# Convolution, RWKV and attention trunk with a two-direction chunked scan

A Trainium2 kernel in Tile, and a series of changes to it. Each change is traced through the code, then its result is given.

The trunk runs convolution layers, an RWKV layer and an attention layer on 768 tokens of width 1024, with activations kept as 128-partition tiles. In `rwkv_scan` the generators `feats`, `grams`, `values`, `inverse`, `inverse64`, `place`, `scan` and `centre` each emit their instructions step by step. `side(p)` lays the steps of the side generators out over 72 slots while `scan(p, d, GS[p])` runs for both directions. Inside `tc.manual_schedule` the tensor, vector, scalar and gpsimd instructions keep the order in which the code emits them, and semaphores are generated from the accesses to each tile. Tags with few buffers, such as `aux` with two PSUM slots and `Vr` and `osq` with one SBUF slot, hand a slot on only after every access of the tile that holds it.

## The inputs

The reference program's inputs, by name, type and shape:

~~~text
x: float32 [1, 512, 1024]
c: float32 [1, 1024]
ctx: float32 [1, 256, 1024]
c_ctx: float32 [1024]
norm_g: float32 [4, 1024]
mod_w: float32 [4, 1024, 3072]
mod_b: float32 [4, 3072]
conv_w_in: float32 [2, 1024, 3072]
conv_dw: float32 [2, 31, 1024]
conv_db: float32 [2, 1024]
conv_ln_g: float32 [2, 1024]
conv_ln_b: float32 [2, 1024]
conv_w_out: float32 [2, 1024, 1024]
rwkv_mu: float32 [1, 6, 1024]
rwkv_w_r: float32 [1, 1024, 1024]
rwkv_w_k: float32 [1, 1024, 1024]
rwkv_w_v: float32 [1, 1024, 1024]
rwkv_w_g: float32 [1, 1024, 1024]
rwkv_w0: float32 [1, 2, 1024]
rwkv_w1: float32 [1, 2, 1024, 64]
rwkv_w2: float32 [1, 2, 64, 1024]
rwkv_a0: float32 [1, 2, 1024]
rwkv_a1: float32 [1, 2, 1024, 64]
rwkv_a2: float32 [1, 2, 64, 1024]
rwkv_k_k: float32 [1, 1024]
rwkv_k_a: float32 [1, 1024]
rwkv_r_k: float32 [1, 16, 64]
rwkv_ln_g: float32 [1, 1024]
rwkv_ln_b: float32 [1, 1024]
rwkv_w_o: float32 [1, 1024, 1024]
attn_w_in: float32 [1, 1024, 6144]
attn_q_g: float32 [1, 128]
attn_k_g: float32 [1, 128]
attn_w_out: float32 [1, 2048, 1024]
final_g: float32 [1024]
~~~

## The kernel

This version passes the check below. Parts that the changes do not touch are left out, as marked.

~~~python
from contextlib import ExitStack
import numpy as np
import concourse.bass as bass
import concourse.tile as tile
from concourse import mybir
F32 = mybir.dt.float32
F32R = mybir.dt.float32r
AF = mybir.ActivationFunctionType
ALU = mybir.AluOpType
AX = mybir.AxisListType
PSUM = bass.MemoryType.PSUM
DRAM = bass.MemoryType.DRAM
D = 1024
P = 128
NT = D // P
CTX = 256
SEQ = 512
TOK = CTX + SEQ
CW = 31
PAD = CW // 2
DEPTH = 4
C_ID, C_ONE, C_BLK, C_TRI, C_MASK, C_END = 0, 128, 256, 384, 512, 640
def shape_constants():
# ... lines 24 to 30 left out
    c[:, C_MASK:C_MASK + P] = np.tile(m, (2, 1))
# ... lines 32 to 41 left out
class Trunk:
    def __init__(self, tc, I, out, upto=DEPTH, dumps=None):
        self.tc, self.nc, self.I, self.out = tc, tc.nc, I, out
        self.upto, self.dumps = upto, dumps or {}
    marks = None
    def mark(self, label):
        if self.marks is not None:
            self.marks.append((int(self.nc.get_next_instruction_name()[2:]), label))
    def vec(self, name, n=1):
        b = self.vbase[name]
        return self.VT[:, b:b + NT * n]
    def load_vectors(self, ctx):
        nc, tc, I = self.nc, self.tc, self.I
        rows = []
        def add(name, ap, n):
            rows.append((name, ap, n * NT))
# ... lines 58 to 74 left out
        self.VT = self.cp.tile([P, nt * P], F32, name="VT")
        self.vbase = {}
        with tc.tile_pool(name="vr", bufs=1) as vp, tc.tile_pool(name="vps", bufs=2, space=PSUM) as vps:
            VR = vp.tile([P, nt, P], F32, name="VR")
# ... lines 79 to 89 left out
            for t in range(nt):
                ps = vps.tile([P, P], F32, name="vps")
                nc.tensor.transpose(ps, VR[:, t, :], self.ident)
                nc.vector.tensor_copy(self.VT[:, t * P:(t + 1) * P], ps)
    def wload(self, src, kt, cols, lo_eng):
        nc = self.nc
        n = kt * cols
        raw = self.wp.tile([P, 1024], F32, tag="wraw", name="wraw")
        nc.sync.dma_start(raw[:, :n].rearrange("p (k c) -> p k c", c=cols),
                          src.rearrange("(k p) c -> p k c", p=P))
        hi = self.wp.tile([P, 1024], F32R, tag="whi", name="whi")
        nc.scalar.activation(hi[:, :n], raw[:, :n], AF.Copy)
        lo = self.wp.tile([P, 1024], F32R, tag="wlo", name="wlo")
# ... lines 103 to 105 left out
    def mm3(self, segs, w, x, kt, m0=0, m=P, k0=0, first=True, last=True):
        nc = self.nc
        (wh, wl), (xh, xl) = w, x
        for k in range(kt):
            for i, (a, b) in enumerate(((wh, xh), (wh, xl), (wl, xh))):
                for ps, ts in segs:
                    nc.tensor.matmul(ps, a[:, k, m0:m0 + m], b[k0 + k][:, ts],
                                     start=first and k == 0 and i == 0,
                                     stop=last and k == kt - 1 and i == 2)
    def modulation(self, i):
# ... lines 116 to 118 left out
        for n in range(6):
            ps = self.ps_s.tile([P, 512], F32, tag="sm", name="mps")
            for h in range(2):
                raw = self.mp.tile([P, 4, 512], F32, tag="mraw", name="mraw")
# ... lines 123 to 128 left out
            row = self.mp.tile([2, 512], F32, tag="mrow", name="mrow")
            nc.vector.tensor_copy(row, ps[0:2, :])
            pt = self.ps_s.tile([P, 512], F32, tag="sm", name="mpt")
# ... lines 132 to 142 left out
    def shift_c(self, i, m, s):
        return self.modT[i][:, m, s:s + 1]
    def gate_c(self, i, m, s):
        return self.modT[i][:, 16 + m, s:s + 1]
    def stat_begin(self, lat_only=False):
        self.stat_ps = self.ps_b.tile([P, 1024], F32, tag="big", name="stat")
        self.stat_segs = [(0, CTX, SEQ)] if lat_only else [(0, CTX, SEQ), (512, 0, CTX)]
    def stat_add(self, m):
        nc = self.nc
        sq = self.tp.tile([P, TOK], F32, tag="sq", name="sq")
        for o, t0, n in self.stat_segs:
            nc.scalar.activation(sq[:, t0:t0 + n], self.xs(m, o // 512), AF.Square)
            nc.tensor.matmul(self.stat_ps[:, o:o + n], self.mean_m, sq[:, t0:t0 + n],
                             start=(m == 0), stop=(m == NT - 1))
    def stat_end(self):
        nc = self.nc
        self.rpool = ExitStack()
        rp = self.rpool.enter_context(self.tc.tile_pool(name="rp", bufs=1, side="right"))
        self.R = R = rp.tile([P, TOK], F32, tag="R", name="R", bufs=1)
        for o, t0, n in self.stat_segs:
            nc.scalar.activation(R[:, t0:t0 + n], self.stat_ps[:, o:o + n], AF.Sqrt, bias=self.eps_n)
            nc.vector.reciprocal(R[:, t0:t0 + n], R[:, t0:t0 + n])
    def segs_of(self, lat_only):
        return [(0, CTX, SEQ)] if lat_only else [(0, CTX, SEQ), (1, 0, CTX)]
    def normed(self, i, R, lat_only):
        nc = self.nc
        out = []
        for m in range(NT):
            hh, hl = self.hhi[:, m, :], self.hlo[:, m, :]
            t = self.tp.tile([P, TOK], F32, tag="t", name="t")
# ... lines 173 to 179 left out
    def conv_layer(self, i, j, lat_only, filler):
# ... lines 181 to 195 left out
        with tc.tile_pool(name="cv", bufs=1) as cv, tc.tile_pool(name="cd", bufs=1, space=DRAM) as cd:
            SGD = [cd.tile([P, TOK], F32, name=f"SGD{m}", tag=f"SGD{m}") for m in range(NT)]
            Y = [cv.tile([P, nout], F32, name=f"Y{m}", tag=f"Y{m}") for m in range(NT)]
            hx = self.hx
            for m in range(NT):
                pss = []
                for part in (1, 0, 2):
                    w = self.wload(w_in[:, part * D + m * P: part * D + (m + 1) * P], NT, P, nc.gpsimd)
                    ps = self.ps_b.tile([P, 1024], F32, tag="big", name="cps")
# ... lines 205 to 208 left out
                th = cv.tile([P, 1024], F32, tag="th", name="th")
                nn = 512 + (0 if lat_only else CTX)
                nc.scalar.activation(th[:, :nn], pb[:, :nn], AF.Tanh, scale=0.5)
                yp = cv.tile([P, width], F32, tag="yp", name="yp", bufs=2)
# ... lines 213 to 219 left out
                sg = cv.tile([P, TOK], F32, tag="sg", name="sg", bufs=2)
# ... lines 221 to 227 left out
                a2 = cv.tile([P, nout], F32, tag="a2", name="a2")
                for q in range(npool):
# ... lines 230 to 233 left out
                    else:
                        a3 = cv.tile([P, nout], F32, tag="a3", name="a3")
# ... lines 236 to 245 left out
            pm = self.ps_b.tile([P, 1024], F32, tag="big", name="pm")
            pq = self.ps_b.tile([P, 1024], F32, tag="big", name="pq")
            for m in range(NT):
                sq = self.tp.tile([P, 783], F32, tag="sq", name="sqy")
# ... lines 250 to 258 left out
            mean = cv.tile([P, TOK], F32, tag="a2", name="mean")
            rs = cv.tile([P, TOK], F32, tag="a3", name="rs")
            m2 = self.tp.tile([P, TOK], F32, tag="t", name="m2")
# ... lines 262 to 266 left out
            for m in range(NT):
                z = self.tp.tile([P, TOK], F32, tag="t", name="z")
                sg = cv.tile([P, TOK], F32, tag="sg", name="sg2", bufs=2)
# ... lines 270 to 281 left out
    def out_proj(self, i, w_out, y, segs):
# ... lines 283 to 285 left out
        for m in range(NT):
            w = self.wload(w_out[:, m * P:(m + 1) * P], NT, P, nc.gpsimd)
            ps = self.ps_b.tile([P, 1024], F32, tag="big", name="ops")
# ... lines 289 to 297 left out
    def rwkv_layer(self, i, dr):
        nc, tc, I = self.nc, self.tc, self.I
        keep = lambda n: [dr.tile([P, TOK], F32, name=f"{n}{m}", tag=f"{n}{m}") for m in range(NT)]
        self.dv, self.dbv, self.dg, self.dy = (keep(n) for n in ("dv", "dbv", "dg", "dy"))
        self.dF = [dr.tile([P, 6, TOK], F32, name=f"dF{m}", tag=f"dF{m}") for m in range(NT)]
        self.dvar = dr.tile([2 * NT, TOK], F32, name="dvar", tag="dvar")
# ... lines 304 to 307 left out
        with tc.tile_pool(name="rk", bufs=1) as rk:
            self.T = [rk.tile([P, TOK], F32, name=f"T{d}", tag=f"T{d}") for d in range(2)]
# ... lines 310 to 314 left out
            self.MS = rk.tile([P, 4, NT], F32, name="MS")
# ... lines 316 to 321 left out
            self.KB = rk.tile([P, 2, NT], F32, name="KB")
            nc.vector.tensor_scalar(out=self.KB[:, 0, :], in0=ka, scalar1=-1.0, scalar2=2.0, op0=ALU.mult, op1=ALU.add)
            nc.vector.tensor_scalar(out=self.KB[:, 1, :], in0=ka, scalar1=0.5, scalar2=None, op0=ALU.mult)
            self.a0h = rk.tile([P, 2 * NT], F32, name="a0h")
# ... lines 326 to 336 left out
        with ExitStack() as c3:
            self.open_pools(c3)
            hp = c3.enter_context(tc.tile_pool(name="yp", bufs=1))
            yh = hp.tile([P, NT, TOK], F32R, name="yh")
            yl = hp.tile([P, NT, TOK], F32R, name="yl")
            rs = hp.tile([2 * NT, TOK], F32, name="rs")
# ... lines 343 to 346 left out
            sel = hp.tile([2 * NT, NT, P], F32, name="sel")
            nc.vector.tensor_copy(sel.rearrange("r m (a c) -> r (m a) c", c=64),
                                  self.ident[0:2 * NT, 0:2 * NT].unsqueeze(2).to_broadcast([2 * NT, 2 * NT, 64]))
            for m in range(NT):
                y = self.tp.tile([P, TOK], F32, tag="t", name="yt")
                nc.sync.dma_start(y, self.dy[m])
                g = self.tp.tile([P, 2, TOK], F32, tag="yg", name="yg")
                nc.sync.dma_start(g[:, 0, :], self.dbv[m])
                nc.sync.dma_start(g[:, 1, :], self.dg[m])
                pr = self.ps_b.tile([P, 1024], F32, tag="big", name="pr")
# ... lines 357 to 366 left out
    def rwkv_features(self, i, c1):
        nc, tc, I = self.nc, self.tc, self.I
        hp = c1.enter_context(tc.tile_pool(name="h1", bufs=1))
        self.mark("L1norm")
        W, MB = TOK + 3, 10
        H = [hp.tile([P, W], F32, name=f"H{m}", tag=f"H{m}") for m in range(NT)]
        XX = [hp.tile([P, W - 2], F32, name=f"XX{m}", tag=f"XX{m}") for m in range(NT)]
        segs = [(0, CTX + 1, CTX, SEQ), (1, 0, 0, CTX)]
        for m in range(NT):
# ... lines 376 to 382 left out
            t = self.tp.tile([P, 783], F32, tag="sq", name="nb")
# ... lines 384 to 389 left out
        fp = c1.enter_context(tc.tile_pool(name="f1", bufs=1))
        mu = self.vec("mu", 6)
        class Mix:
            def __init__(mx, n):
                mx.n, mx.h, mx.l = n, [], []
            def step(mx):
# ... lines 396 to 398 left out
                t = self.tp.tile([P, 783], F32, tag="mt", name="mt")
# ... lines 400 to 402 left out
                h = fp.tile([P, W - 2], F32R, tag="mh", name="mh", bufs=MB)
                nc.scalar.activation(h, t, AF.Copy)
                l = fp.tile([P, W - 2], F32R, tag="ml", name="ml", bufs=MB)
# ... lines 406 to 408 left out
            def all(mx):
                for _ in range(NT):
                    mx.step()
                return mx.h, mx.l
        self.mark("L1lora")
        def project(w, x):
            ps = self.ps_b.tile([P, 1024], F32, tag="big", name="pps")
            self.mm3([(ps[:, 0:CTX], slice(0, CTX)), (ps[:, 512:1024], slice(CTX + 1, CTX + 1 + SEQ))], w, x, NT)
            return ps
        psegs = [(0, 0, CTX), (512, CTX, SEQ)]
        def evac(dst, ps, f):
            for o, t0, n in psegs:
                f(dst[:, t0:t0 + n], ps[:, o:o + n], t0, n)
        def lora(x, name):
            wr = self.wp.tile([P, 1024], F32, tag="wraw", name="lraw")
            wv = wr.rearrange("p (k c) -> p k c", c=P)
            for d in range(2):
                nc.sync.dma_start(wv[:, :, 64 * d:64 * d + 64], I[name][0][d].rearrange("(k p) c -> p k c", p=P))
            hi = self.wp.tile([P, 1024], F32R, tag="whi", name="lhi")
            nc.scalar.activation(hi, wr, AF.Copy)
            lo = self.wp.tile([P, 1024], F32R, tag="wlo", name="llo")
            nc.vector.tensor_tensor(out=lo, in0=wr, in1=hi.bitcast(F32), op=ALU.subtract)
            return (hi.rearrange("p (k c) -> p k c", c=P), lo.rearrange("p (k c) -> p k c", c=P)), x
        def wcol(name, m):
            return self.wload(I[name][0][:, m * P:(m + 1) * P], NT, P, nc.vector)
# ... lines 434 to 447 left out
        HA, HB = slice(0, 64), slice(64, 128)
        m1, m4, mk, mv, mr, mg = (Mix(n) for n in (1, 4, 2, 3, 0, 5))
        A2 = fp.tile([P, D], F32, name="A2")
        nc.sync.dma_start(A2, I["rwkv_a2"][0].rearrange("d l c -> (d l) c"))
        AL = fp.tile([P, TOK], F32, name="AL")
# ... lines 453 to 465 left out
        def k_body(m, ps):
            k = self.tp.tile([P, TOK], F32, tag="t", name="k")
# ... lines 468 to 470 left out
            kp = fp.tile([P, TOK], F32, tag="f0", name="kp", bufs=2)
            nc.gpsimd.tensor_scalar(out=kp, in0=k, scalar1=self.vec("k_k")[:, m:m + 1], scalar2=0.0, op0=ALU.mult, op1=ALU.add)
            sq = self.tp.tile([P, TOK], F32, tag="sq", name="ksq")
            nc.scalar.activation(sq, kp, AF.Square)
            return kp, sq
        def k_post(m, st):
            kp, sq = st
            pn = self.ps_b.tile([P, 1024], F32, tag="big", name="pn")
            rn = fp.tile([P, TOK], F32, tag="f1", name="rn")
# ... lines 480 to 488 left out
        def v_body(m, ps):
            v = self.tp.tile([P, TOK], F32, tag="t", name="v")
            evac(v, ps, lambda d, p, t0, n: nc.scalar.activation(d, p, AF.Copy))
            nc.sync.dma_start(self.dv[m], v)
            if m == 0:
                last()
        def none(m, st):
            pass
        phase("L1v", "rwkv_w_v", mv, mr, v_body, none, ahead)
        ahead = [wcol("rwkv_w_r", 0), wcol("rwkv_w_r", 1)]
        def r_body(m, ps):
            r = self.tp.tile([P, TOK], F32, tag="t", name="r")
            evac(r, ps, lambda d, p, t0, n: nc.scalar.activation(d, p, AF.Copy))
            nc.sync.dma_start(self.dF[m][:, 3, :], r)
            ta = []
            for d in range(2):
                pa = self.ps_b.tile([P, 1024], F32, tag="big", name="pa")
                w = slice(64 * d, 64 * d + 64)
                t = fp.tile([P, TOK], F32, tag=f"f{d}", name=f"ta{d}", bufs=2 - d)
# ... lines 508 to 513 left out
            k = self.tp.tile([P, TOK], F32, tag="mt2", name="kl")
            for n, h in ((1, HA), (0, HB)):
                nc.sync.dma_start(k[h], self.dF[m][h, n, :])
            q = self.tp.tile([P, TOK], F32, tag="sq", name="q")
            nc.vector.scalar_tensor_tensor(out=q, in0=k, scalar=self.vec("r_k")[:, m:m + 1], in1=r, op0=ALU.mult, op1=ALU.mult)
            u = fp.tile([P, TOK], F32, tag="f2", name="u")
# ... lines 520 to 524 left out
        def r_post(m, q):
            pb = self.ps_b.tile([P, 1024], F32, tag="big", name="pb")
            v = self.tp.tile([P, TOK], F32, tag="mt2", name="vl")
            nc.sync.dma_start(v, self.dv[m])
            bv = fp.tile([P, TOK], F32, tag="f3", name="bv")
            for o, t0, n in psegs:
                nc.tensor.matmul(pb[:, o:o + n], self.blk, q[:, t0:t0 + n], start=True, stop=True)
                nc.vector.tensor_tensor(out=bv[:, t0:t0 + n], in0=pb[:, o:o + n], in1=v[:, t0:t0 + n], op=ALU.mult)
            nc.sync.dma_start(self.dbv[m], bv)
        last2 = phase("L1r", "rwkv_w_r", mr, mg, r_body, r_post, ahead)
        ahead = [wcol("rwkv_w_g", 0), wcol("rwkv_w_g", 1)]
        def g_body(m, ps):
            g = self.tp.tile([P, TOK], F32, tag="t", name="g")
            evac(g, ps, lambda d, p, t0, n: nc.scalar.activation(d, p, AF.Silu))
            nc.sync.dma_start(self.dg[m], g)
            if m == 0:
                last2()
        phase("L1g", "rwkv_w_g", mg, None, g_body, none, ahead)
    def rwkv_scan(self, c2):
        nc, tc = self.nc, self.tc
        C = 64
        HF = 384
        NQ = 6
        EH = -float(np.exp(-0.5))
        tr = c2.enter_context(tc.tile_pool(name="tr", bufs=1))
        sc = c2.enter_context(tc.tile_pool(name="scn", bufs=2))
        ds = c2.enter_context(tc.tile_pool(name="dsc", bufs=2, space=DRAM))
        ps = c2.enter_context(tc.tile_pool(name="pscan", bufs=1, space=PSUM))
        ident = self.ident
        A, B = slice(0, 64), slice(64, 128)
        self.mark("L1scan")
        RW = [sc.tile([P, P], F32, name=f"RW{d}{e}", tag=f"RW{d}{e}", bufs=1) for d in range(2) for e in range(2)]
# ... lines 557 to 560 left out
        ARP = sc.tile([P, NQ, 2 * P], F32, name="ARP", tag="ARP", bufs=1)
        nc.gpsimd.memset(ARP[A, :, P:], 0.0)
        nc.gpsimd.memset(ARP[B, :, 0:P], 0.0)
        V = [sc.tile([P, HF + 2 * C], F32, name=f"V{d}", tag=f"V{d}", bufs=1) for d in range(2)]
        for d in range(2):
            nc.gpsimd.memset(V[d][:, 0:C], 0.0)
            nc.gpsimd.memset(V[d][:, C + HF:], 0.0)
        blk2 = sc.tile([P, 2], F32, name="blk2", tag="blk2", bufs=1)
        nc.vector.tensor_copy(blk2, self.blk64[:, ::C])
        def pieces(h, d):
            if d == 0:
                return [(0, h * HF, HF)]
            return [(0, CTX + HF, HF - CTX), (HF - CTX, 0, CTX)] if h == 0 else [(0, CTX, HF)]
        def sm(name, tag="sm", bufs=2):
            return ps.tile([P, 512], F32, tag=tag, name=name, bufs=bufs)
        def aux(name):
            return sm(name, "aux")
        ch = lambda a: a.rearrange("p (q t) -> p q t", t=C)
        def feats(p, h, d, G):
            F = tr.tile([P, 5, HF], F32, tag="F", name="F")
# ... lines 581 to 592 left out
            for j in range(3):
                nc.tensor.matmul(pz[:, j * P:(j + 1) * P], self.T[d][:, h * HF + j * P:h * HF + (j + 1) * P], Rw,
                                 start=True, stop=True)
            yield
            sg = tr.tile([P, HF], F32, tag="sg", name="sg")
            nc.scalar.activation(sg, pz[:, :HF], AF.Tanh, scale=0.5)
            yield
            nc.vector.tensor_scalar(out=sg, in0=sg, scalar1=0.5, scalar2=0.5, op0=ALU.mult, op1=ALU.add)
# ... lines 601 to 604 left out
            def slot(s):
                M = tr.tile([P, HF], F32, tag="M", name="M")
                nc.gpsimd.tensor_scalar(out=M, in0=F[:, 4, :], scalar1=self.MS[:, 2 * s + 1, p:p + 1],
                                        scalar2=self.MS[:, 2 * s, p:p + 1], op0=ALU.mult, op1=ALU.add)
                nc.gpsimd.tensor_tensor(out=F[:, s, :], in0=F[:, s, :], in1=M, op=ALU.mult)
            slot(0)
            yield
            Dt = tr.tile([P, NQ, C + 1], F32, tag="Dt", name="Dt")
            iD = tr.tile([P, HF], F32, tag="sg", name="iD")
            nc.gpsimd.memset(Dt[:, :, 0:1], 1.0)
            nc.scalar.activation(Dt[:, :, 1:], ch(pc[:, :HF]), AF.Exp, scale=EH)
            slot(1)
            yield
            nc.scalar.activation(iD, pc[:, :HF], AF.Exp, scale=-EH)
            AR = sc.tile([P, NQ, 2, C], F32, tag="AR", name="AR", bufs=10)
            nc.gpsimd.tensor_tensor(out=AR[:, :, 0, :], in0=ch(fv[2]), in1=Dt[:, :, 0:C], op=ALU.mult)
            DC = sc.tile([P, NQ], F32, tag="DC", name="DC", bufs=10)
# ... lines 622 to 627 left out
            BK = tr.tile([P, NQ, 2, C], F32, tag="BK", name="BK")
# ... lines 629 to 632 left out
        def grams(p, h, d, G):
            BK = G["BK", h, d]
            GM = sc.tile([P, NQ, 2 * P], F32, tag="GM", name="GM", bufs=9)
            G["GM", h, d] = GM
            pg = {}
            def gram(u):
                if u % 2 == 0:
                    pg[u] = sm("pg").rearrange("p (e c) -> p e c", c=2 * P)
                nc.tensor.matmul(pg[u - u % 2][:, u % 2, :], BK[:, u].rearrange("p s t -> p (s t)"), ARP[:, u, :], start=True, stop=True)
            def mask(u):
                nc.vector.tensor_tensor(out=GM[:, u:u + 2, :].rearrange("p e (a c) -> p (e a) c", c=P),
                                        in0=pg[u].rearrange("p e (a c) -> p (e a) c", c=P),
                                        in1=self.mask.unsqueeze(1).to_broadcast([P, 4, P]), op=ALU.mult)
# ... lines 646 to 659 left out
            BKT = sc.tile([P, NQ, P], F32, tag="BKT", name="BKT", bufs=9)
            G["BKT", h, d] = BKT
            pt = {}
            def turn(u):
                pt[u] = sm("pt").rearrange("p (e c) -> p e c", c=P)
                for e in range(3):
                    nc.tensor.transpose(pt[u][:, e, :], BK[:, u + e].rearrange("p s t -> p (s t)"), ident)
# ... lines 667 to 673 left out
            yield
            nc.scalar.activation(BKT[:, 0:3, :], pt[0][:, 0:3], AF.Copy)
            turn(3)
            yield
            nc.scalar.activation(BKT[:, 3:6, :], pt[3][:, 0:3], AF.Copy)
            yield
        def values(p, h, G):
            VT = sc.tile([P, 2, NQ, P], F32, tag="VT", name="VT", bufs=3)
            G["VT", h] = VT
            pend = None
            for d in range(2):
                if d == 0:
                    dst = V[d][:, C:C + HF]
                else:
                    Vr = tr.tile([P, HF], F32, tag="Vr", name="Vr")
                    dst = Vr
                for o, t0, w in pieces(h, d):
                    nc.sync.dma_start(dst[:, o:o + w], self.dv[p][:, t0:t0 + w])
            yield
            for d in range(2):
                for w0, n in ((0, 4), (4, 3)):
                    pt = aux("pv").rearrange("p (e c) -> p e c", c=P)
                    for e in range(n):
                        w = w0 + e
                        nc.tensor.transpose(pt[:, e, :], V[d][:, w * C:(w + 2) * C], ident)
                    yield
                    na = min(n, NQ - w0)
                    nc.vector.tensor_copy(VT[B, d, w0:w0 + na, 0:C], pt[B, 0:na, 0:C])
                    b0 = 1 if w0 == 0 else 0
                    nc.scalar.activation(VT[A, d, w0 + b0 - 1:w0 + n - 1, C:2 * C], pt[A, b0:n, C:2 * C], AF.Copy)
                    if d == 0 and w0 == 0:
                        nc.scalar.activation(V[1][:, C:C + HF], Vr[:, ::-1], AF.Copy)
                    yield
        def load_inverse(G):
            G["inst"] = inst = tr.tile([P, 32, 32], F32, tag="inst", name="inst")
            nc.sync.dma_start(inst[0:96], G["gd"].rearrange("a u s t -> (a u) s t"))
        def inverse(p, G):
            inst = G["inst"]
            Ti = tr.tile([P, 32, 32], F32, tag="Ti", name="Ti")
            nc.gpsimd.memset(Ti[0:96], 0.0)
            nc.gpsimd.memset(Ti[0:96].rearrange("p a b -> p (a b)")[:, ::33], 1.0)
            Tt = sc.tile([P, 24, C], F32, tag="Tt", name="Tt")
            G["Tt"] = Tt
            for hb in (1, 3):
                nc.gpsimd.memset(Tt[hb * 32:(hb + 1) * 32, :, 0:32], 0.0)
            yield
            for j in range(31):
                n, c = 31 - j, j + 1
                tm = tr.tile([P, 256], F32, tag="tm", name="tm")
                o = tm[0:96, 0:n * c].rearrange("p (a b) -> p a b", b=c)
                nc.vector.tensor_tensor(out=o, in0=inst[0:96, j, j + 1:32].unsqueeze(2).to_broadcast([96, n, c]),
                                        in1=Ti[0:96, j, 0:c].unsqueeze(1).to_broadcast([96, n, c]), op=ALU.mult)
                yield
                nc.vector.tensor_tensor(out=Ti[0:96, j + 1:32, 0:c], in0=Ti[0:96, j + 1:32, 0:c], in1=o, op=ALU.add)
                yield
            nc.vector.tensor_copy(inst[0:96], Ti[0:96].rearrange("p a b -> p b a"))
            td = ds.tile([4, 24, 32, 32], F32, tag="td", name="td")
            ttd = ds.tile([4, 24, 32, 32], F32, tag="ttd", name="ttd")
            nc.sync.dma_start(td.rearrange("a u s t -> (a u) s t"), Ti[0:96])
            nc.sync.dma_start(ttd.rearrange("a u s t -> (a u) s t"), inst[0:96])
            TP = tr.tile([P, 24, 32], F32, tag="TP", name="TP")
            for hb in range(4):
                rows = slice(hb * 32, (hb + 1) * 32)
                if hb % 2 == 0:
                    nc.sync.dma_start(TP[rows], td[hb].rearrange("u s t -> s u t"))
                c0 = (hb % 2) * 32
                nc.sync.dma_start(Tt[rows, :, c0:c0 + 32], ttd[hb].rearrange("u s t -> s u t"))
            G["TP"] = TP
            yield
        def inverse64(p, G):
            X = TP = G["TP"]
            Tt = G["Tt"]
            px = {}
            def left(g):
                px[g] = aux("px")
                for u in range(12):
                    GM = G["GM", g, u // 6]
                    for r0 in (0, 64):
                        nc.tensor.matmul(px[g][r0 + 32:r0 + 64, u * 32:(u + 1) * 32],
                                         GM[r0:r0 + 32, u % 6, r0 * 2 + 32:r0 * 2 + 64], TP[r0:r0 + 32, g * 12 + u, :],
                                         start=True, stop=True)
            def keep(g):
                for r0 in (32, 96):
                    r = slice(r0, r0 + 32)
                    nc.vector.tensor_copy(X[r, g * 12:g * 12 + 12, :], px[g][r, 0:384].rearrange("p (u c) -> p u c", c=32))
            def right(g):
                for u in range(12):
                    for r0 in (0, 64):
                        nc.tensor.matmul(px[g][r0:r0 + 32, u * 32:(u + 1) * 32], X[r0 + 32:r0 + 64, g * 12 + u, :],
                                         Tt[r0 + 32:r0 + 64, g * 12 + u, 32:64], start=True, stop=True)
            def store(g):
                for r0 in (0, 64):
                    r = slice(r0, r0 + 32)
                    nc.scalar.activation(Tt[r, g * 12:g * 12 + 12, 32:64], px[g][r, 0:384].rearrange("p (u c) -> p u c", c=32), AF.Copy)
            left(0)
            yield
            keep(0)
            left(1)
            yield
            keep(1)
            right(0)
            yield
            store(0)
            right(1)
            yield
            store(1)
            yield
        def place(p, h, G):
            for d in range(2):
                GM, AR = G["GM", h, d], G["AR", h, d]
                for hd, rows in ((0, A), (1, B)):
                    nc.scalar.activation(GM[rows, :, hd * P:hd * P + C], AR[rows, :, 0, :], AF.Copy)
                yield
        def scan(p, d, G):
            if d == 0:
                G["O"] = sc.tile([P, TOK], F32, tag="O", name="O")
            O, Tt = G["O"], G["Tt"]
            for i in range(12):
                h, q = divmod(i, NQ)
                VT, GM, AR, BKT = (G["VT", h], *(G[n, h, d] for n in ("GM", "AR", "BKT")))
                dc = G["DC", h, d][:, q:q + 1]
                hc = lambda hd: slice(hd * C, (hd + 1) * C)
                pc = ps.tile([P, 3, C], F32, tag=f"c{d}", name=f"c{d}")
                pO = ps.tile([P, C], F32, tag=f"o{d}", name=f"o{d}")
# ... lines 798 to 804 left out
                Z = sc.tile([P, C], F32, tag=f"Z{d}", name="Z", bufs=1)
                nc.scalar.activation(Z, pc[:, 0, :], AF.Copy)
                if 0 < i < 11:
                    SD = sc.tile([P, C], F32, tag=f"SD{d}", name="SD", bufs=1)
                    for hd, own in ((0, A), (1, B)):
                        nc.scalar.activation(SD[own], VT[own, d, q, hc(hd)], AF.Copy, scale=dc[own])
                yield
                tu = (h * 2 + d) * NQ + q
# ... lines 813 to 815 left out
                nc.vector.tensor_copy(VT[A, d, q, 0:C], pc[A, 1, :])
                nc.scalar.activation(VT[B, d, q, C:2 * C], pc[B, 1, :], AF.Copy)
                yield
                if i < 11:
# ... lines 820 to 825 left out
                if i < 11:
                    h2, q2 = divmod(i + 1, NQ)
                    for hd, own in ((0, A), (1, B)):
                        S = G["VT", h2][own, d, q2, hc(hd)]
# ... lines 830 to 836 left out
                if i in (0, 1, 4, 5, 6, 7):
                    nc.scalar.activation(oc, pO, AF.Copy)
                else:
                    nc.vector.tensor_tensor(out=oc, in0=pO, in1=oc, op=ALU.add)
                yield
        def centre(p, G):
            O = G["O"]
            n = CTX
            vr = tr.tile([2, TOK], F32, tag="vr", name="vr")
            pm, sq = {}, {}
            def mean(t):
                pm[t] = aux("gm")
                nc.tensor.matmul(pm[t][:, :n], self.blk64, O[:, t * n:(t + 1) * n], start=True, stop=True)
            def take(t):
                o = O[:, t * n:(t + 1) * n]
                nc.vector.tensor_tensor(out=o, in0=o, in1=pm[t][:, :n], op=ALU.subtract)
            def var(t):
                nc.tensor.matmul(pm[t][0:2, n:2 * n], blk2, sq[t], start=True, stop=True)
            def keep(t):
                nc.scalar.activation(vr[:, t * n:(t + 1) * n], pm[t][0:2, n:2 * n], AF.Copy)
            def square(t):
                sq[t] = tr.tile([P, n], F32, tag="osq", name="osq")
                nc.scalar.activation(sq[t], O[:, t * n:(t + 1) * n], AF.Square)
            mean(0)
            yield
            mean(1)
            yield
            take(0)
            yield
            take(1)
            square(0)
            yield
            yield
            var(0)
            yield
            yield
            keep(0)
            square(1)
            yield
            mean(2)
            yield
            var(1)
            yield
            take(2)
            yield
            keep(1)
            square(2)
            nc.sync.dma_start(self.dy[p], O)
            yield
            yield
            var(2)
            yield
            yield
            keep(2)
            nc.sync.dma_start(self.dvar[2 * p:2 * p + 2, :], vr)
            yield
        def named(g, label):
            while True:
                self.mark(label)
                try:
                    v = next(g)
                except StopIteration:
                    return
                yield v
        GS = [{} for _ in range(NT)]
        for p in range(NT):
            GS[p]["gd"] = ds.tile([4, 24, 32, 32], F32, tag="gd", name="gd", bufs=3)
        quarters = [(p, h, d) for p in range(NT) for h in range(2) for d in range(2)]
        empty = lambda: iter(())
        fg = [named(feats(*q, GS[q[0]]), f"feats{n}") for n, q in enumerate(quarters)]
        gg = [named(grams(*q, GS[q[0]]), f"grams{n}") for n, q in enumerate(quarters)]
        FEATS = {1: 0, 3: 1, 5: 2, 7: 3, 9: 4, 10: 5, 12: 6, 16: 7, 17: 8}
        GRAMS = (2, 4, 6, 8, 10, 12, 13, 14, 15)
        def stream():
            if fg:
                next(fg[0])
            for n in range(-1, len(quarters)):
                for s in range(18):
# ... lines 915 to 917 left out
                    else:
                        if s in GRAMS and n >= 0:
                            next(gg[n])
                        if s in FEATS and n + 1 < len(quarters):
                            next(fg[n + 1])
                    yield
        def side(p):
            nxt = 0 <= p + 1 < NT
            G = GS[p + 1] if nxt else None
            plan = {}
            def put(s, f):
                plan.setdefault(s, []).append(f)
            def run(g, slots):
                for s in slots:
                    put(s, lambda g=g: next(g, None))
            if p >= 1:
                run(named(centre(p - 1, GS[p - 1]), f"centre{p - 1}"), range(2, 18))
            if nxt:
                run(named(values(p + 1, 0, G), f"values{p + 1}"), [0] + list(range(18, 26)))
                put(17, lambda: load_inverse(G))
                iv = named(inverse(p + 1, G), f"inverse{p + 1}")
                run(iv, (19, 51))
                run(named(values(p + 1, 1, G), f"values{p + 1}"), [40] + list(range(52, 60)))
                run(named(inverse64(p + 1, G), f"inverse64{p + 1}"), range(63, 68))
                run(named(place(p + 1, 0, G), f"place{p + 1}"), range(68, 70))
                run(named(place(p + 1, 1, G), f"place{p + 1}"), range(70, 72))
            for s in range(72):
                if nxt and 20 <= s < 51:
                    next(iv)
                yield
                if nxt and 20 <= s < 51:
                    next(iv)
                for f in plan.get(s, ()):
                    f()
                yield
        ET = mybir.EngineType
        with tc.manual_schedule(engines={nc.tensor.engine, nc.vector.engine, nc.scalar.engine, nc.gpsimd.engine}):
            X = stream()
            for _ in range(4 * 18):
                next(X)
            for p in range(-1, NT):
                Y = side(p)
                chain = [named(scan(p, d, GS[p]), f"scan{p}") for d in range(2)] if p >= 0 else None
                for s in range(72):
                    if chain:
# ... lines 963 to 967 left out
                    next(Y)
            for _ in named(centre(NT - 1, GS[NT - 1]), f"centre{NT - 1}"):
                pass
    def open_x(self):
        self.xpool = ExitStack()
        self.xcpool = ExitStack()
        xp = self.xpool.enter_context(self.tc.tile_pool(name="xp", bufs=1, side="right"))
        self.xl = [xp.tile([P, SEQ], F32, name=f"xl{m}", tag=f"xl{m}") for m in range(NT)]
        xc = self.xcpool.enter_context(self.tc.tile_pool(name="xcp", bufs=1, side="right"))
        self.xc = [xc.tile([P, CTX], F32, name=f"xc{m}", tag=f"xc{m}") for m in range(NT)]
    def xs(self, m, s):
        return self.xc[m] if s else self.xl[m]
    def open_pools(self, c):
        self.ps_b = c.enter_context(self.tc.tile_pool(name="ps_b", bufs=3, space=PSUM))
        self.ps_s = c.enter_context(self.tc.tile_pool(name="ps_s", bufs=2, space=PSUM))
        self.wp = c.enter_context(self.tc.tile_pool(name="wp", bufs=3))
        self.tp = c.enter_context(self.tc.tile_pool(name="tp", bufs=2))
    def dump_x(self, name, s):
        if name not in self.dumps:
            return
        for m in range(NT):
            self.nc.sync.dma_start(self.dumps[name][m * P:(m + 1) * P, :], self.xs(m, s))
    def build(self, ctx):
        nc, tc, I = self.nc, self.tc, self.I
        self.cp = cp = ctx.enter_context(tc.tile_pool(name="const", bufs=1))
        C = cp.tile([P, C_END], F32, name="C")
# ... lines 994 to 996 left out
        self.mean_m = cp.tile([P, P], F32, name="mean_m")
        nc.vector.memset(self.mean_m, 1.0 / D)
        self.blk64 = cp.tile([P, P], F32, name="blk64")
        nc.vector.tensor_scalar(out=self.blk64, in0=self.blk, scalar1=1.0 / 64, scalar2=None, op0=ALU.mult)
        eps = cp.tile([P, 4], F32, name="eps")
# ... lines 1002 to 1004 left out
        self.modT = [cp.tile([P, 24, 2], F32, name=f"modT{i}", tag=f"modT{i}") for i in range(DEPTH)]
        self.gs = [cp.tile([P, NT, 2], F32, name=f"gs{i}", tag=f"gs{i}") for i in range(DEPTH)]
        self.load_vectors(ctx)
        self.sc = cp.tile([P, NT, 2], F32, name="sc")
# ... lines 1009 to 1014 left out
        with ExitStack() as c0:
            self.open_pools(c0)
            self.mp = c0.enter_context(tc.tile_pool(name="mp", bufs=2))
            hp = c0.enter_context(tc.tile_pool(name="hp", bufs=1))
            self.hhi = hp.tile([P, NT, TOK], F32R, name="hhi")
            self.hlo = hp.tile([P, NT, TOK], F32R, name="hlo")
            self.hx = ([self.hhi[:, m, :] for m in range(NT)], [self.hlo[:, m, :] for m in range(NT)])
            mod0 = self.modulation(0)
            with tc.tile_pool(name="xin", bufs=2) as xin:
                for t in range(TOK // P):
                    xt = xin.tile([P, D], F32, name="xt")
                    src = I["ctx"][0][t * P:(t + 1) * P, :] if t < 2 else I["x"][0][(t - 2) * P:(t - 1) * P, :]
                    nc.sync.dma_start(xt, src)
                    for g in range(2):
                        ps = self.ps_s.tile([P, 512], F32, tag="sm", name="xps")
# ... lines 1030 to 1042 left out
            def fill():
                for i in range(1, DEPTH):
                    yield from self.modulation(i)
# ... lines 1046 to 1050 left out
        with tc.tile_pool(name="dr", bufs=1, space=DRAM) as dr:
# ... lines 1052 to 1060 left out
        with ExitStack() as c3:
            self.open_pools(c3)
            hp = c3.enter_context(tc.tile_pool(name="hp", bufs=1))
            self.hhi = hp.tile([P, NT, TOK], F32R, name="hhi3")
            self.hlo = hp.tile([P, NT, TOK], F32R, name="hlo3")
# ... lines 1066 to 1068 left out
    def final(self, c3):
        nc, tc = self.nc, self.tc
        self.mark("final")
        fp = c3.enter_context(tc.tile_pool(name="fp", bufs=2))
        fg = fp.tile([P, D], F32, name="fg", bufs=1)
        nc.sync.dma_start(fg, self.I["final_g"].rearrange("(a d) -> a d", a=1).partition_broadcast(P).rearrange("p a d -> p (a d)"))
        for t in range(SEQ // P):
            ps = self.ps_b.tile([P, D], F32, tag="big", name="fps")
            for m in range(NT):
                nc.tensor.transpose(ps[:, m * P:(m + 1) * P], self.xl[m][:, t * P:(t + 1) * P], self.ident)
            o = fp.tile([P, D], F32, tag="fo", name="fo")
            ss = fp.tile([P, 2], F32, tag="ss", name="ss")
            nc.scalar.activation(o, ps, AF.Square, accum_out=ss[:, 0:1])
            nc.scalar.activation(ss[:, 1:2], ss[:, 0:1], AF.Sqrt, scale=1.0 / D, bias=self.eps_n)
            nc.vector.reciprocal(ss[:, 1:2], ss[:, 1:2])
            nc.vector.scalar_tensor_tensor(out=o, in0=ps, scalar=ss[:, 1:2], in1=fg, op0=ALU.mult, op1=ALU.mult)
            nc.sync.dma_start(self.out[0][t * P:(t + 1) * P, :], o)
    def attn_layer(self, i):
        nc, tc, I = self.nc, self.tc, self.I
        HD, QW, KVW = 128, 2048, 1024
        SCALE = HD ** -0.5
        w_in, w_out = I["attn_w_in"][0], I["attn_w_out"][0]
        with ExitStack() as c:
            self.ps_b = c.enter_context(tc.tile_pool(name="aps_b", bufs=2, space=PSUM))
            sm = c.enter_context(tc.tile_pool(name="aps_s", bufs=4, space=PSUM))
            hp = c.enter_context(tc.tile_pool(name="ah", bufs=1))
            self.mark("L2norm")
            self.hhi = hp.tile([P, NT, TOK], F32R, name="hhi2")
            self.hlo = hp.tile([P, NT, TOK], F32R, name="hlo2")
            hx = ([self.hhi[:, m, :] for m in range(NT)], [self.hlo[:, m, :] for m in range(NT)])
            with tc.tile_pool(name="atp", bufs=2) as self.tp:
# ... lines 1100 to 1103 left out
            self.wp = c.enter_context(tc.tile_pool(name="awp", bufs=2))
            self.tp = c.enter_context(tc.tile_pool(name="atq", bufs=1))
            cs = c.enter_context(tc.tile_pool(name="acs", bufs=1))
            ap = c.enter_context(tc.tile_pool(name="ap", bufs=1))
            tabs = {}
            with tc.tile_pool(name="agn", bufs=1) as gp:
                rt = gp.tile([P, 2, 4, HD], F32, name="rt")
                for n in range(2):
                    nc.sync.dma_start(rt[:, n], I["rope"][n].rearrange("(t p) d -> p t d", p=P))
                for nm in ("q", "k"):
                    g = cs.tile([P, HD], F32, name=f"g{nm}", tag=f"g{nm}")
                    nc.sync.dma_start(g, I[f"attn_{nm}_g"].partition_broadcast(P).rearrange("p a d -> p (a d)"))
                    sw = gp.tile([P, HD], F32, name=f"sw{nm}", tag=f"sw{nm}")
# ... lines 1117 to 1119 left out
                    for n, gg in ((0, g), (1, sw)):
                        t = cs.tile([P, 4, HD], F32, name=f"tab{nm}{n}", tag=f"tab{nm}{n}")
# ... lines 1122 to 1124 left out
            def project_tok(c0, toks):
                banks = [sm.tile([P, 2, 256], F32, tag="sm", name="pj") for _ in range((len(toks) + 1) // 2)]
                outs = [(banks[n // 2][:, n % 2, :], t) for n, t in enumerate(toks)]
                for kh in range(2):
                    wh, wl = self.wload(w_in[kh * 512:(kh + 1) * 512, c0:c0 + 256], 4, 256, nc.gpsimd)
                    for n, (o, t) in enumerate(outs):
                        ts = slice(t * P, (t + 1) * P)
                        for k in range(4):
                            xh, xl = hx[0][kh * 4 + k][:, ts], hx[1][kh * 4 + k][:, ts]
                            for e, (a, b) in enumerate(((xh, wh), (xh, wl), (xl, wh))):
                                nc.tensor.matmul(o, a, b[:, k, :], start=kh == 0 and k == 0 and e == 0 and n % 2 == 0,
                                                 stop=kh == 1 and k == 3 and e == 2 and n % 2 == 1)
                return outs
            def rms_heads(outs, raw, ss):
                for n, (o, t) in enumerate(outs):
                    nc.vector.tensor_copy(raw[:, n, :], o)
                    for hd in range(2):
                        j = ap.tile([P, HD], F32, tag="junk", name="junk", bufs=2)
                        nc.scalar.activation(j, o[:, hd * HD:(hd + 1) * HD], AF.Square, accum_out=ss[:, n, hd:hd + 1])
            def rope_to(raw, ss, n, lt, nm):
# ... lines 1145 to 1152 left out
                t1 = ap.tile([P, 2, HD], F32, tag="t1", name="t1")
                nc.vector.tensor_tensor(out=t1, in0=rv, in1=tabs[nm, 0][:, lt].unsqueeze(1).to_broadcast([P, 2, HD]), op=ALU.mult)
                t2 = ap.tile([P, 2, HD], F32, tag="t2", name="t2")
# ... lines 1156 to 1162 left out
            def split(hi, lo, src):
                nc.scalar.activation(hi, src, AF.Copy)
                nc.vector.tensor_tensor(out=lo, in0=src, in1=hi.bitcast(F32), op=ALU.subtract)
            def rstd(ss, n):
                nc.scalar.activation(ss[:, :n], ss[:, :n], AF.Sqrt, scale=1.0 / HD, bias=self.eps_n)
                nc.vector.reciprocal(ss[:, :n], ss[:, :n])
            for g in range(4):
                self.mark(f"L2kv{g}")
                outs = project_tok(QW + g * 256, range(6))
                rawk = ap.tile([P, 6, 256], F32, tag="rawk", name="rawk")
                ss = ap.tile([P, 6, 2], F32, tag="ssk", name="ssk")
                rms_heads(outs, rawk, ss)
                outs = project_tok(QW + KVW + g * 256, range(6))
                Vh = ap.tile([P, 6, 256], F32R, tag="Vh", name="Vh")
                Vl = ap.tile([P, 6, 256], F32R, tag="Vl", name="Vl")
# ... lines 1178 to 1182 left out
                Kh = ap.tile([P, 2, TOK], F32R, tag="Kh", name="Kh")
                Kl = ap.tile([P, 2, TOK], F32R, tag="Kl", name="Kl")
                for hd in range(2):
                    for t0, n in ((0, 4), (4, 2)):
                        pt = sm.tile([P, 4, P], F32, tag="sm", name="kt")
# ... lines 1188 to 1191 left out
                OGh = ap.tile([P, 4, SEQ], F32R, tag="OGh", name="OGh")
                OGl = ap.tile([P, 4, SEQ], F32R, tag="OGl", name="OGl")
# ... lines 1194 to 1196 left out
                def queries(kv):
                    outs = project_tok(g * 512 + kv * 256, range(2, 6))
                    rawq = ap.tile([P, 4, 256], F32, tag="rawq", name="rawq")
                    ss = ap.tile([P, 4, 2], F32, tag="ssq", name="ssq")
# ... lines 1201 to 1204 left out
                    for hd in range(2):
                        pt = sm.tile([P, 4, P], F32, tag="sm", name="qt")
                        for e in range(4):
                            nc.tensor.transpose(pt[:, e, :], rawq[:, e, hd * HD:(hd + 1) * HD], self.ident)
                        qh = ap.tile([P, SEQ], F32R, tag="qh", name="qh", bufs=2)
                        ql = ap.tile([P, SEQ], F32R, tag="ql", name="ql", bufs=2)
                        split(qh, ql, pt.rearrange("p a b -> p (a b)"))
                        heads[2 * kv + hd] = (qh, ql)
                def scores(n):
# ... lines 1214 to 1216 left out
                    for qt in range(4):
                        qs = slice(qt * P, (qt + 1) * P)
                        ps = self.ps_b.tile([P, 1024], F32, tag="big", name="sps")
# ... lines 1220 to 1222 left out
                        st = ap.tile([P, 4], F32, tag="st", name="st", bufs=4)
                        nc.vector.tensor_reduce(out=st[:, 0:1], in_=ps[:, :TOK], op=ALU.max, axis=AX.X)
                        nc.vector.tensor_scalar(out=st[:, 1:2], in0=st[:, 0:1], scalar1=-SCALE, scalar2=None, op0=ALU.mult)
                        p = ap.tile([P, TOK], F32, tag="P", name="Pm", bufs=4)
# ... lines 1227 to 1231 left out
                def attend(n, Pr):
                    kv = n // 2
                    w = self.wload(w_in[:, QW + 2 * KVW + (g * 4 + n) * HD:QW + 2 * KVW + (g * 4 + n + 1) * HD], NT, HD, nc.gpsimd)
                    pg = sm.tile([P, SEQ], F32, tag="sm", name="pgt")
                    self.mm3([(pg, slice(CTX, TOK))], w, hx, NT)
                    th = ap.tile([P, SEQ], F32, tag="th", name="th")
                    nc.scalar.activation(th, pg, AF.Tanh, scale=0.5)
                    nc.vector.scalar_tensor_tensor(out=th, in0=th, scalar=1.0, in1=pg, op0=ALU.add, op1=ALU.mult)
                    po = sm.tile([P, SEQ], F32, tag="sm", name="po")
                    for kt in range(6):
                        pt = sm.tile([P, 4, P], F32, tag="sm", name="ptp")
                        for qt in range(4):
                            nc.tensor.transpose(pt[:, qt, :], Pr[qt][:, kt * P:(kt + 1) * P], self.ident)
                        ph = ap.tile([P, SEQ], F32R, tag="ph", name="ph", bufs=2)
                        pl = ap.tile([P, SEQ], F32R, tag="pl", name="pl", bufs=2)
# ... lines 1247 to 1250 left out
                    og = ap.tile([P, SEQ], F32, tag="og", name="og")
# ... lines 1252 to 1264 left out
                for m2 in range(0, NT, 2):
                    w = self.wload(w_out[g * 512:(g + 1) * 512, m2 * P:(m2 + 2) * P], 4, 256, nc.gpsimd)
                    for e in range(2):
                        m = m2 + e
                        ps = sm.tile([P, SEQ], F32, tag="sm", name="pop")
# ... lines 1270 to 1276 left out
def trunk(tc, I, out, upto=DEPTH, dumps=None):
    with ExitStack() as ctx:
        t = Trunk(tc, I, out, upto, dumps)
        t.build(ctx)
        t.rpool.close()
        t.xcpool.close()
        t.xpool.close()
_INS = ['x', 'c', 'ctx', 'c_ctx', 'norm_g', 'mod_w', 'mod_b',
# ... lines 1285 to 1289 left out
def kernel(**inputs):
# ... lines 1291 to 1297 left out
    for name, a in given.items():
        arrays[f"in_{name}_dram"] = a
        I[name] = nc.dram_tensor(f"in_{name}_dram", a.shape, mybir.dt.from_np(a.dtype), kind="ExternalInput").ap()
    out = nc.dram_tensor("out_0_dram", (1, SEQ, D), F32, kind="ExternalOutput").ap()
# ... lines 1302 to 1306 left out
~~~

## The check

Each version is built for the chip and then run in the instruction-level simulator with its race detector on. The run must end, and the outputs must be finite and agree with the reference within bounds. A version can fail by a data race (a PSUM bank conflict among them), a semaphore race, a deadlock, NaN or inf, wrong values, a read of memory that it has not written, or a refusal by the build. The simulator fills memory that was never written with NaN and refuses most reads of bytes that still belong to an earlier tile. Tile gives a tile its slot at its first write; tiles of one tag take their slots in the order in which the code first writes them, while other ready work may be reordered; a deadlock over slots is found when the kernel is built.

## Change 1, to the kernel above

~~~diff
--- before.py
+++ after.py
@@ -866,6 +866,7 @@
             take(1)
             square(0)
             yield
+            mean(2)
             yield
             var(0)
             yield
@@ -877,15 +878,11 @@
             yield
             var(1)
             yield
-            take(2)
-            yield
             keep(1)
             square(2)
-            nc.sync.dma_start(self.dy[p], O)
             yield
             yield
             var(2)
-            yield
             yield
             keep(2)
             nc.sync.dma_start(self.dvar[2 * p:2 * p + 2, :], vr)
@@ -931,9 +928,9 @@
                 for s in slots:
                     put(s, lambda g=g: next(g, None))
             if p >= 1:
-                run(named(centre(p - 1, GS[p - 1]), f"centre{p - 1}"), range(2, 18))
+                run(named(centre(p - 1, GS[p - 1]), f"centre{p - 1}"), range(2, 15))
             if nxt:
-                run(named(values(p + 1, 0, G), f"values{p + 1}"), [0] + list(range(18, 26)))
+                run(named(values(p + 1, 0, G), f"values{p + 1}"), [0] + list(range(15, 23)))
                 put(17, lambda: load_inverse(G))
                 iv = named(inverse(p + 1, G), f"inverse{p + 1}")
                 run(iv, (19, 51))
~~~

The change adds an earlier `mean(2)` to `centre`, removes `take(2)`, the `self.dy[p]` store and two yields, and moves the slots of `centre` and `values`. Two things are to be checked: whether every part of `self.dy` and `self.dvar` read later is still written with centred results within `range(2, 15)`, and whether `aux` has a free slot for `pm[2]` at the added call.

The diff deletes `nc.sync.dma_start(self.dy[p], O)`, while `rwkv_layer` still loads `nc.sync.dma_start(y, self.dy[m])`; with `take(2)` gone, piece 2 of `O` also stays uncentred. `centre` now has 14 steps, with `keep(2)` and the `self.dvar` store in the last, and `range(2, 15)` resumes it 13 times. These are faults of data, which show only when instructions execute.

The `aux` tag has `bufs=2`. `mean(0)` and `mean(1)` occupy both slots in steps 1 and 2. The added `mean(2)` is step 5; `var(0)` is step 6, `keep(0)` step 8, `var(1)` step 10 and `keep(1)` step 11. `tc.manual_schedule` keeps the tensor engine in code order, so `var(0)` cannot pass `mean(2)`.

`mean(2)` waits for the slot of `pm[0]`, whose release waits for `keep(0)`, which waits for `var(0)`, which stands behind `mean(2)`. `pm[1]` depends on `var(1)`, behind it as well. Slots are assigned while the kernel is built, so this deadlock is met before any data is read.

Verdict: it deadlocks.

Result: the version deadlocked.

~~~text
DeadlockException: Deadlock detected!
Tile Vr_8707 (needed by I-8708, InstDMACopy from kernel.py::691) is waiting for a slot of tag 'Vr' (without tag= or offset=, a tile's tag is its name) of pool 'tr' (bufs=1); all of that tag's slots are held by Vr_8157.
Tile F_8366 (needed by I-8367, InstDMACopy from kernel.py::582) is waiting for a slot of tag 'F' (without tag= or offset=, a tile's tag is its name) of pool 'tr' (bufs=1); all of that tag's slots are held by F_8141.
Tile gm_8222 (needed by I-8223, InstMatmult from kernel.py::849) is waiting for a slot of tag 'aux' of pool 'pscan' (bufs=2); all of that tag's slots are held by gm_8178, gm_8186.
If the tiles on a line above must be live at the same time, raise bufs= for their tag or give some of them another tag.
[cut]
~~~

## Change 2, to the kernel above

~~~diff
--- before.py
+++ after.py
@@ -931,9 +931,9 @@
                 for s in slots:
                     put(s, lambda g=g: next(g, None))
             if p >= 1:
-                run(named(centre(p - 1, GS[p - 1]), f"centre{p - 1}"), range(2, 18))
+                run(named(centre(p - 1, GS[p - 1]), f"centre{p - 1}"), range(2, 15))
             if nxt:
-                run(named(values(p + 1, 0, G), f"values{p + 1}"), [0] + list(range(18, 26)))
+                run(named(values(p + 1, 0, G), f"values{p + 1}"), [0] + list(range(15, 23)))
                 put(17, lambda: load_inverse(G))
                 iv = named(inverse(p + 1, G), f"inverse{p + 1}")
                 run(iv, (19, 51))
~~~

The change gives `centre` the slots `range(2, 15)` instead of `range(2, 18)` and starts the later steps of `values(p + 1, 0, G)` at slot 15. Two things are to be checked: whether the `aux` tiles of `values` and `centre` get and release their slots in the new order, and whether the slots given to `centre` carry it through `keep(2)` and the `self.dvar` store.

`centre` takes its `aux` tiles in slots 2 to 14 and `values(p + 1, 0, G)` takes its own from slot 15. In `centre`, `pm[2]` is written in step 9, after `keep(0)` in step 8, and `keep(1)` follows in step 12, so `pm[0]` and `pm[1]` are released. `pm[2]` has its matmul in step 9 and its read by `take(2)` in step 11. `values` uses one tile per pair of steps, and no wait points forward.

The body of `centre` has 16 yields. `square(2)` and the `self.dy[p]` store are in step 12, step 13 is empty, `var(2)` is step 14, and `keep(2)` with `nc.sync.dma_start(self.dvar[2 * p:2 * p + 2, :], vr)` is step 16. `run` puts one `next` per slot, and `range(2, 15)` has 13 slots.

So in turns 1 to 7 `centre(p - 1, GS[p - 1])` stops after step 13 and never stores its two rows. Only `centre(NT - 1, ...)`, run to its end after the loop, does. 14 of the 16 rows of `dvar` remain unwritten, hence NaN.

Verdict: it produces NaN or inf.

Result: the version produced NaN or inf.

~~~text
NonfiniteError: dvar_3422 has 10752 nan elements, 87.5%
~~~

## Change 3, to the kernel above

~~~diff
--- before.py
+++ after.py
@@ -691,6 +691,8 @@
                     nc.sync.dma_start(dst[:, o:o + w], self.dv[p][:, t0:t0 + w])
             yield
             for d in range(2):
+                if d == 1:
+                    nc.scalar.activation(V[d][:, C:C + HF], Vr[:, ::-1], AF.Copy)
                 for w0, n in ((0, 4), (4, 3)):
                     pt = aux("pv").rearrange("p (e c) -> p e c", c=P)
                     for e in range(n):
@@ -701,8 +703,6 @@
                     nc.vector.tensor_copy(VT[B, d, w0:w0 + na, 0:C], pt[B, 0:na, 0:C])
                     b0 = 1 if w0 == 0 else 0
                     nc.scalar.activation(VT[A, d, w0 + b0 - 1:w0 + n - 1, C:2 * C], pt[A, b0:n, C:2 * C], AF.Copy)
-                    if d == 0 and w0 == 0:
-                        nc.scalar.activation(V[1][:, C:C + HF], Vr[:, ::-1], AF.Copy)
                     yield
         def load_inverse(G):
             G["inst"] = inst = tr.tile([P, 32, 32], F32, tag="inst", name="inst")
@@ -850,42 +850,30 @@
             def take(t):
                 o = O[:, t * n:(t + 1) * n]
                 nc.vector.tensor_tensor(out=o, in0=o, in1=pm[t][:, :n], op=ALU.subtract)
+                sq[t] = tr.tile([P, n], F32, tag="osq", name="osq")
+                nc.scalar.activation(sq[t], o, AF.Square)
             def var(t):
                 nc.tensor.matmul(pm[t][0:2, n:2 * n], blk2, sq[t], start=True, stop=True)
             def keep(t):
                 nc.scalar.activation(vr[:, t * n:(t + 1) * n], pm[t][0:2, n:2 * n], AF.Copy)
-            def square(t):
-                sq[t] = tr.tile([P, n], F32, tag="osq", name="osq")
-                nc.scalar.activation(sq[t], O[:, t * n:(t + 1) * n], AF.Square)
             mean(0)
             yield
+            take(0)
             mean(1)
             yield
-            take(0)
-            yield
+            var(0)
+            yield
+            keep(0)
             take(1)
-            square(0)
-            yield
-            yield
-            var(0)
-            yield
-            yield
-            keep(0)
-            square(1)
-            yield
+            yield
+            var(1)
             mean(2)
             yield
-            var(1)
-            yield
+            keep(1)
             take(2)
             yield
-            keep(1)
-            square(2)
+            var(2)
             nc.sync.dma_start(self.dy[p], O)
-            yield
-            yield
-            var(2)
-            yield
             yield
             keep(2)
             nc.sync.dma_start(self.dvar[2 * p:2 * p + 2, :], vr)
@@ -931,13 +919,13 @@
                 for s in slots:
                     put(s, lambda g=g: next(g, None))
             if p >= 1:
-                run(named(centre(p - 1, GS[p - 1]), f"centre{p - 1}"), range(2, 18))
+                run(named(centre(p - 1, GS[p - 1]), f"centre{p - 1}"), range(10, 18))
             if nxt:
-                run(named(values(p + 1, 0, G), f"values{p + 1}"), [0] + list(range(18, 26)))
+                run(named(values(p + 1, 0, G), f"values{p + 1}"), range(0, 9))
                 put(17, lambda: load_inverse(G))
                 iv = named(inverse(p + 1, G), f"inverse{p + 1}")
                 run(iv, (19, 51))
-                run(named(values(p + 1, 1, G), f"values{p + 1}"), [40] + list(range(52, 60)))
+                run(named(values(p + 1, 1, G), f"values{p + 1}"), range(50, 59))
                 run(named(inverse64(p + 1, G), f"inverse64{p + 1}"), range(63, 68))
                 run(named(place(p + 1, 0, G), f"place{p + 1}"), range(68, 70))
                 run(named(place(p + 1, 1, G), f"place{p + 1}"), range(70, 72))
~~~

The change moves the reversed copy of `Vr` into `V[1]`, folds `square` into `take`, shortens `centre` to eight steps and moves the slots of `centre` and `values`. Two things are to be checked: whether each `osq` and `aux` tile in `centre` has its last read issued before its slot is needed again, and whether `V[1]` and `VT` are filled before their readers and after their earlier users.

The eight steps of `centre` are: `mean(0)`; `take(0)`, `mean(1)`; `var(0)`; `keep(0)`, `take(1)`; `var(1)`, `mean(2)`; `keep(1)`, `take(2)`; `var(2)` and the `self.dy[p]` store; `keep(2)` and the `self.dvar` store. `range(10, 18)` has eight slots. Of the two `aux` slots, `pm[2]` needs one in step 5, and `keep(0)` ended `pm[0]` in step 4. The one `osq` slot passes to `sq[1]` in step 4 after `var(0)` in step 3, and to `sq[2]` in step 6 after `var(1)` in step 5.

`values(p + 1, 0, G)` fills slots 0 to 8, so its `aux` reads precede `mean(0)` in slot 10. The copy into `V[1]` is issued in slot 5, before the `V[1]` transposes of slots 5 and 7; for `h = 1` these are slots 55 and 57.

`VT` has three slots. The write in slot 2 reuses a tile of `scan(p - 1)`, whose chain belongs to the turn before. The write in slot 52 reuses the tile of chunks 0 to 5, half of the 12 in 72 slots. Both tiles are full before the turn of `scan(p + 1)`.

Verdict: it passes the check.

Result: the version passed the check.

## Change 4, to the kernel above

~~~diff
--- before.py
+++ after.py
@@ -850,6 +850,8 @@
             def take(t):
                 o = O[:, t * n:(t + 1) * n]
                 nc.vector.tensor_tensor(out=o, in0=o, in1=pm[t][:, :n], op=ALU.subtract)
+                sq[t] = tr.tile([P, n], F32, tag="osq", name="osq")
+                nc.scalar.activation(sq[t], o, AF.Square)
             def var(t):
                 nc.tensor.matmul(pm[t][0:2, n:2 * n], blk2, sq[t], start=True, stop=True)
             def keep(t):
~~~

The change makes `take` also allocate an `osq` tile and write the square of its piece of `O`, while the `square` calls stay. Two things are to be checked: whether the single `osq` slot is released by each earlier tile before the next one is first written, and whether each `var(t)` reads an `sq[t]` that holds the square of the centred piece `t`.

`osq` lives in pool `tr`, opened with `bufs=1`, and six tiles per `centre` now pass through its slot. The order of first writes is `take(0)`, `take(1)`, `square(0)`, `square(1)`, `take(2)`, `square(2)`, in steps 3, 4, 4, 8, 11 and 12. The tiles of `take(0)`, `take(1)` and `take(2)` have one access each, the `AF.Square` write, so they are released once it is done. The tile of `square(0)` is read by `var(0)` in step 6, before step 8; that of `square(1)` by `var(1)` in step 10, before step 11. Every wait for the slot points to an instruction already emitted, so the manual order holds no circle.

Each `square(t)` rebinds `sq[t]` after `take(t)` did, and each stands before its `var(t)`: steps 4 and 6, 8 and 10, 12 and 14. It squares `O[:, t * n:(t + 1) * n]`, from which `take(t)` has already subtracted `pm[t]` in steps 3, 4 and 11. Thus `blk2` multiplies squares of centred pieces, the same numbers as without the added lines.

Verdict: it passes the check.

Result: the version passed the check.

## Change 5, on top of change 4

~~~diff
--- before.py
+++ after.py
@@ -691,6 +691,8 @@
                     nc.sync.dma_start(dst[:, o:o + w], self.dv[p][:, t0:t0 + w])
             yield
             for d in range(2):
+                if d == 1:
+                    nc.scalar.activation(V[d][:, C:C + HF], Vr[:, ::-1], AF.Copy)
                 for w0, n in ((0, 4), (4, 3)):
                     pt = aux("pv").rearrange("p (e c) -> p e c", c=P)
                     for e in range(n):
@@ -701,8 +703,6 @@
                     nc.vector.tensor_copy(VT[B, d, w0:w0 + na, 0:C], pt[B, 0:na, 0:C])
                     b0 = 1 if w0 == 0 else 0
                     nc.scalar.activation(VT[A, d, w0 + b0 - 1:w0 + n - 1, C:2 * C], pt[A, b0:n, C:2 * C], AF.Copy)
-                    if d == 0 and w0 == 0:
-                        nc.scalar.activation(V[1][:, C:C + HF], Vr[:, ::-1], AF.Copy)
                     yield
         def load_inverse(G):
             G["inst"] = inst = tr.tile([P, 32, 32], F32, tag="inst", name="inst")
@@ -939,7 +939,7 @@
                 put(17, lambda: load_inverse(G))
                 iv = named(inverse(p + 1, G), f"inverse{p + 1}")
                 run(iv, (19, 51))
-                run(named(values(p + 1, 1, G), f"values{p + 1}"), [40] + list(range(52, 60)))
+                run(named(values(p + 1, 1, G), f"values{p + 1}"), range(50, 59))
                 run(named(inverse64(p + 1, G), f"inverse64{p + 1}"), range(63, 68))
                 run(named(place(p + 1, 0, G), f"place{p + 1}"), range(68, 70))
                 run(named(place(p + 1, 1, G), f"place{p + 1}"), range(70, 72))
~~~

The change moves the reversed copy of `Vr` into `V[1]` to the start of the `d == 1` pass in `values`, and runs `values(p + 1, 1, G)` in `range(50, 59)`. Two things are to be checked: whether every transpose of `V[1]` comes after the copy from the current `Vr`, and whether the new slots let `VT` and `aux` tiles be obtained and filled before `scan` needs them.

`values` has nine steps. For `h = 0` they fall in slot 0 and slots 18 to 25, for `h = 1` in slots 50 to 58. The moved copy `nc.scalar.activation(V[d][:, C:C + HF], Vr[:, ::-1], AF.Copy)` begins step 6, ahead of the first `d == 1` transposes, and the last ones follow in step 8. Both read `V[1]` after the copy through a tracked dependency. `Vr` is loaded in slots 0 and 50 and copied in slots 22 and 55, so its single slot is free before each load. The next copy into `V[1]` follows the transposes of slots 22 and 24.

For `h = 1`, `aux` tiles are written in slots 51, 53, 55 and 57 and read one slot later. `centre` ends by slot 17, the `h = 0` steps of `values` end by slot 25 and `inverse64` starts at 63, so nothing else among the side steps draws on `aux` in slots 51 to 58. `VT` has `bufs=3`: the write in slot 52 takes the `h = 0` tile of `scan(p)`, used by chunks 0 to 5 of the 12 that share 72 slots. `VT` is full after slot 58, and `scan(p + 1)` begins in the next turn.

Verdict: it passes the check.

Result: the version passed the check.
